# A change to a kernel

A Trainium2 kernel in raw Bass. Each change is traced through the code before it is run; then its result is given, and at the end why.

## The inputs

From the reference program:

~~~python
D_MODEL = 1024
BATCH = 1
SEQ = 256
DEPTH = 2
HEAD_DIM = 64
ROPE_THETA = 10000.0
A_Q_HEADS = 8
A_KV_HEADS = 2
A_WINDOW = 128
A_BLOCK = 128
B_Q_HEADS = 8
B_Q_RANK = 256
B_IDX_HEADS = 8
B_IDX_DIM = HEAD_DIM
B_TOPK_MAX = 256
B_QBLOCK = 128
C_HEADS = 16
C_BLOCK = 256
C_TOPK = 3
C_QCHUNK = 16
D_FF = 4 * D_MODEL
N_EVEN = (DEPTH + 1) // 2
N_ODD = DEPTH // 2
DN_ALPHA = (2 * DEPTH) ** 0.25
DN_BETA = (8 * DEPTH) ** -0.25
LN_EPS = 1e-5
RMS_EPS = 1e-6
AB_WIDTHS = (A_Q_HEADS * HEAD_DIM, A_KV_HEADS * HEAD_DIM, A_KV_HEADS * HEAD_DIM,
             B_Q_RANK, HEAD_DIM, HEAD_DIM, B_IDX_DIM, B_IDX_HEADS)
AB_IN_WIDTH = sum(AB_WIDTHS)
AB_MIX_WIDTH = (A_Q_HEADS + B_Q_HEADS) * HEAD_DIM
C_WIDTH = C_HEADS * HEAD_DIM
N_A_LAYERS = DEPTH // 2
N_B_LAYERS = DEPTH - N_A_LAYERS
HGRN_EXPAND = 128
HGRN_HEADS = D_MODEL // HGRN_EXPAND
HGRN_DK = HGRN_EXPAND
HGRN_DV = D_MODEL // HGRN_HEADS
HGRN_CHUNK = 64
MLA_HEADS = 16
MLA_NOPE = 128
MLA_ROPE = 64
MLA_V = 128
def setup_inputs(seed=0):
    out = dict(first_inputs(seed))
    for name, value in second_inputs(seed + 1).items():
        if name != "x":
            out[name + "_2"] = value
    return out
def setup_inputs(seed=0):
    import zlib
    import numpy as np
    out = dict(_drawn_inputs(seed))
    spreads = {}
    factors = {'ab_q_norm': 8.0,
     'ab_sinks': 6.295,
     'hgrn_norm_2': 3.351,
     'hgrn_g_norm_2': 4.693,
     'mla_norm_2': 8.0,
     'mla_q_norm_2': 8.0,
     'kv_in_norm_2': 8.0,
     'kv_norm_2': 8.0,
     'final_norm_2': 8.807,
     'mlp_norm_2': 4.258}
    for name, (base, spread) in spreads.items():
        noise = np.random.default_rng([zlib.crc32(name.encode()), seed]).standard_normal(out[name].shape)
        drawn = base * np.exp(spread * noise) if base else spread * noise
        out[name] = __import__('jax').numpy.asarray(drawn.astype(out[name].dtype))
    for name, factor in factors.items():
        out[name] = (out[name] * factor).astype(out[name].dtype)
    return out
~~~

## The kernel

This version passes the check below. Parts that the changes do not touch are left out, as marked.

~~~python
import math
import concourse.bass as bass
from concourse import mybir
from contextlib import ExitStack
D = 1024
SEQ = 256
P = 128
TT = SEQ // P
KT = D // P
HD = 64
D_FF = 4 * D
HEADS_A, KV_A, HEADS_B, HEADS_C = 8, 2, 8, 16
TOPK = min(256, SEQ // 4)
IDX_HEADS = 8
HG_HEADS = 8
# ... lines 16 to 23 left out
AB = 0
M0 = AB + 11
CU = M0 + 32
M1 = CU + 16
HG = M1 + 32
M2 = HG + 20
ML = M2 + 32
M3 = ML + 18
UNITS = M3 + 32
PAIRS = D_FF // 256
COL = {}
# ... lines 35 to 56 left out
ADAW = HTF + 2048
ADAC = ADAW + 3 * D
# ... lines 59 to 64 stand in the diff
    return A[:, at:at + 2 * D]
def two_block_kernel(nc, stream, ada_w, ada_b, x, x_t, pos, cols, ln_g, ln_b, sinks, g_norm, final_norm,
# ... lines 67 to 72 left out
    with ctx:
        def sb(name, shape, dt=f32):
            return ctx.enter_context(nc.sbuf_tensor(name, shape, dt))
        def sem(name):
            return ctx.enter_context(nc.semaphore(name))
# ... lines 78 to 84 left out
        A = sb("A", [P, ARENA])
        ident = sb("ident", [P, P])
        perm = sb("perm", [P, P])
        ones = sb("ones", [P, P])
# ... lines 89 to 94 left out
        silu_c = sb("silu_c", [P, KT])
# ... lines 96 to 112 left out
        B = [banks[:, i, :] for i in range(8)]
        def arena(at, *shape):
            n = 1
            for s in shape:
                n *= s
            v = A[:, at:at + n]
            if len(shape) == 2:
                v = v.rearrange("p (a b) -> p a b", a=shape[0])
            return v
        def two(v):
            return v.rearrange("p (a b) -> p a b", a=2)
        hTf = arena(HTF, KT, SEQ)
        cT_f = arena(HTF + 1024, 2, SEQ)
        ada_acc, gate_r = arena(ADAC, 3 * D), arena(GATE, D)
        ANGLES = SCR + 6 * D
        START_CONSTS = HTF + 3 * 512
        gate_bufs = [((0, 2), X[:, :, :].rearrange("p t d -> p (t d)")), ((2, 5), arena(ADAW, 3 * D)),
                     ((5, 7), arena(SCR + 2 * D, 2 * D)), ((7, 8), arena(HTF, D))]
        gate_w = [buf[:, D * i:D * i + D] for (k0, k1), buf in gate_bufs for i in range(k1 - k0)]
# ... lines 132 to 138 stand in the diff
        R_hi, R_lo = R[:, 0], R[:, 1]
        u_hi = [R[:, 0, 2 * i:2 * i + 2, :] for i in range(2)]
        u_lo = [R[:, 1, 2 * i:2 * i + 2, :] for i in range(2)]
        AB_QK = SCR
        AB_TOK = SCR + 16 * 256
# ... lines 144 to 150 left out
        C_V, C_QK = SCR, SCR + 2048
        C_TMP = C_QK + 4096
        H_Q, H_K, H_F, H_V, H_G, H_ST = 0, 2048, 4096, 6144, 8192, 10240
# ... lines 154 to 157 left out
        L_QN, L_KN, L_QR, L_KR, L_V = 2048, 6144, 10240, 12288, 12544
# ... lines 159 to 165 left out
        m8, iw = arena(AB_MASK + 192, 2, 8), arena(AB_MASK + 208, TT, IDX_HEADS)
# ... lines 167 to 169 left out
        raw_full = [sem(f"raw_full{i}") for i in range(SLOTS)]
        ld_start = [sem(f"ld_start{i}") for i in range(START_BUFS)]
        (hi_done, lo_done, unit_done, fill_done, fill_read, u_ready, v_step, y_done, y_read, rstd_ready,
# ... lines 173 to 178 stand in the diff
            "ld_fn"))
        (consts_ready, c_exp, ang_ready, trig_done, ada_used, gate_used, acc_zero, pool_zero, ada_col, col_ready, gate_ps, gate_read, turn_f,
         turn_ps, roped, s_done, max_done, exp_done, t_done, pt_done, pv_done, o_done) = map(sem, (
            "consts_ready", "c_exp", "ang_ready", "trig_done", "ada_used", "gate_used", "acc_zero", "pool_zero", "ada_col", "col_ready", "gate_ps",
            "gate_read", "turn_f", "turn_ps", "roped", "s_done", "max_done", "exp_done", "t_done", "pt_done", "pv_done",
            "o_done"))
        (ix_ps, ix_relu, ix_used, chosen, e_done, silu_done, lb_in, lb_exp, lv_ps, lv_used, s01_done, ho_ps, ho_sq, ho_read, sq_done, half_ready, staged, o_ready,
         out_ready, stored, duo_scores, duo_max, duo_exp, duo_diag, duo_turned, duo_probs, duo_out, duo_hi, duo_ready) = map(sem, (
# ... lines 187 to 191 left out
        def duo(g):
            buf = [A[:, HTF + 768 * (g % 2) + 384 * e:][:, 0:384] for e in range(2)]
            if g < 8:
# ... lines 195 to 197 left out
                q, k, mask, units = ((g, 4 + kv, "band", (AB + 1, AB + 2, AB + 5 + kv)) if g < 4 else
# ... lines 199 to 204 left out
            return dict(q=q, k=k, v=v, p=buf, diag=[q, k], mask="causal", units=(CU + j, CU + 4 + 2 * j, CU + 5 + 2 * j),
                        bank=0 if c == 6 else 4, to=[t_[:, c, :] for t_ in (R_hi, R_lo)])
        def head(n):
            pp = A[:, HTF + 384 * (n % 2):][:, 0:384], A[:, HTF + 768 + 384 * (n % 2):][:, 0:384]
            return dict(qk=[(tile_at(L_QN, n), tile_at(L_KN, n), 0, NOPE),
                            (tile_at(L_QR, n // 2), tile_at(L_KR, 0), 64 * (n % 2), ROPE)],
                        v=[A[:, L_V + 2 * D * t + 128 * n:][:, 0:128] for t in range(TT)], o=tile_at(L_QN, n), pp=pp,
                        units=(ML + 1, ML + 4) + ((ML + 3, ML + 5, ML + 6) if n < 8 else (ML + 7, ML + 8, ML + 9)))
        O_TILES = {"hg": [tile_at(H_F, j) for j in range(8)],
                   "la": [tile_at(L_QN, j) for j in range(8)], "lb": [tile_at(L_QN, 8 + j) for j in range(8)]}
        STAGE = {"hg": (HTF, HTF + 512), "la": (TURNED, TURNED), "lb": (HTF, HTF + 512)}
# ... lines 216 to 218 left out
        def fills(u, form, src, reader, dsts):
# ... lines 220 to 226 stand in the diff
            return [("rest", u)]
        def downs(u0, groups, after=None):
            s, n_ = [], len(groups)
            for j, g in enumerate(groups):
                if j < n_ - 2:
                    s += [("down", u0 + j, g, j == 0)] + (after or {}).get(j, []) + rest(u0 + j + SLOTS)
            return s + [("last", u0 + n_ - 2, groups[-2:])]
        def ab_steps():
# ... lines 235 to 242 left out
            s += rope(4) + [("gate_sum", 4, 2)] + rest(AB + 5)
# ... lines 244 to 250 stand in the diff
            s += fills(AB + 5, "T", "h", "rope", [AB_TMP]) + some(2) + rope(10)
            s += [("index", h) for h in range(3)] + rest(AB + 8)
            s += fills(AB + 6, "T", "h", "rope", [AB_TMP]) + some(2) + rope(0)
            s += [("index", h) for h in range(3, IDX_HEADS)] + rope(2) + rest(AB + 9)
            for i in range(8 + DUO_LAG):
                s += [("duo", i, 0, 8)]
                if i < TOPK // 16:
# ... lines 258 to 264 stand in the diff
            return s + downs(AB + 7, [0, 1, 2, 3], {0: whole(1, 6), 1: whole(1, 7)})
        def c_steps():
            s = []
            for j in range(4):
                s += fills(CU + j, "N", "h", "plain", [arena(C_V, TT, D)[:, :, 256 * j:256 * j + 256]])
# ... lines 270 to 304 left out
        def mla_steps():
# ... lines 306 to 322 left out
            s += fills(ML + 6, "T", "cq", "plain", [A[:, L_QN + 512 * i:][:, 0:512] for i in range(4)]) + rest(ML + 10)
            late = fills(ML + 7, "T", "ckv", "plain", [A[:, L_KN + 2048 + 512 * i:][:, 0:512] for i in range(4)])
            late += values(ML + 8, 1)
            late += fills(ML + 9, "T", "cq", "plain", [A[:, L_QN + 2048 + 512 * i:][:, 0:512] for i in range(4)])
            for n in range(MLA_HEADS + LAG):
                s += [("head", n)]
                take = 2 if n % 2 else 1
                s, late = s + late[:take], late[take:]
                if n in (3, 6, 8):
                    s += rest({3: ML + 11, 6: ML + 12, 8: ML + 13}[n])
                if n in (11, 13, 15, 17):
                    s += turn_pair("la", (n - 11) // 2)
            assert not late
            return s + downs(ML + 10, list(range(8)), {0: turn_pair("lb", 0) + turn_pair("lb", 1),
                                                       1: turn_pair("lb", 2) + turn_pair("lb", 3)})
        own = lambda name, at=0: (vec[:, COL[name] + at:COL[name] + at + KT], zero8)
        mod = (sc_c, bi_c)
        def bound(b, what, last_unit, sb_, second=None, lead=()):
# ... lines 341 to 354 stand in the diff
        def D_unit(u0, k):
            return u0 + (2 * k + 2 if k < PAIRS - 1 else 2 * PAIRS - 1)
# ... lines 357 to 359 left out
        def _(sp):
            def load(u, s):
                sp.dma_start(raw[:, s, :], stream[u]).then_inc(raw_full[s], 16)
            def load_start(k):
                if k >= START_BUFS:
                    sp.wait_ge(ada_used, adas_before(0, k - START_BUFS + 1))
                sp.dma_start(START_BUF(A, k), ada_w[0, k, :, 0:2 * D]).then_inc(ld_start[k % START_BUFS], 16)
# ... lines 367 to 382 left out
            for (k0, k1), buf in gate_bufs[:-1]:
                sp.dma_start(buf.rearrange("p (k n) -> p k n", n=D),
                             ada_w[0, k0:k1, :, 2 * D:3 * D].rearrange("k p n -> p k n")).then_inc(ld_gate, 16)
# ... lines 386 to 401 left out
        def _(pe):
            n = dict(fill=0, rope=0, turn=0, plain=0, e=0, pair=0, c=0, gates=0, y=0, norm=0, half=0, f=4, staged=0)
            held = {}
# ... lines 405 to 407 left out
            def claim(b):
                if b in held:
                    pe.wait_ge(*held[b])
# ... lines 411 to 420 left out
            def fill(u, part, parts, form, src, reader):
# ... lines 422 to 426 left out
                if u not in led:
# ... lines 428 to 430 left out
                    if u and src != "R":
                        pe.wait_ge(pair_ready, made[src])
# ... lines 433 to 439 left out
                    else:
                        for a in range(1 if form == "Th" else 2):
                            o = bank[:, 256 * a:256 * a + 256]
                            for k in range(kts):
# ... lines 444 to 447 left out
                                if form == "N":
                                    at = P * a
                                    last = mm3(o, hh[:, k, at:at + P], hl[:, k, at:at + P], wh[:, k, 0:256],
                                               wl[:, k, 0:256], k == 0, k == kts - 1)
                                else:
                                    at = 256 * part + P * a
# ... lines 454 to 461 left out
            def lead(units):
                for t in range(TT):
                    if t == 1:
                        groups(1)
                    for i, u in enumerate(units):
# ... lines 467 to 471 left out
                        for k in range(KT):
                            if i == 0 and k % 4 == 0:
                                pe.wait_ge(pair_ready, n["pair"] - 1 + k // 4)
                            at = P * t
# ... lines 476 to 594 left out
            def pv(k):
# ... lines 596 to 599 left out
                pt = h["pp"][1]
                pe.matmul(B[7][:, 0:P], pt[:, 0:P], h["v"][0], start=True, stop=True, skip_group_check=True)
# ... lines 602 to 608 stand in the diff
                        claim((f0 + kp) % 2)
                    else:
                        pe.wait_ge(fill_read, k + (p0 - 1))
                    pe.wait_ge(lo_done, u + 1)
                    wh = w_hi[:, s, :].rearrange("p (k n) -> p k n", k=KT)
                    wl = w_lo[:, s, :].rearrange("p (k n) -> p k n", k=KT)
                    for a in range(2):
                        for kt in range(KT):
                            if isinstance(k, int) and k == 0 and a == 0 and kt % 4 == 0:
                                pe.wait_ge(pair_ready, n["pair"] - 1 + kt // 4)
                            last = mm3(B[(f0 + kp) % 2][:, 256 * a:256 * a + 256],
                                       wh[:, kt, P * a:P * a + P], wl[:, kt, P * a:P * a + P],
                                       hT_hi[:, kt, :], hT_lo[:, kt, :], kt == 0, kt == KT - 1)
                    last.then_inc(unit_done, 1)
                def dn(k, kp, u, s, first=False):
                    pe.wait_ge(lo_done, u + 1)
                    pe.wait_ge(u_ready, PAIRS * m + k + 1)
                    down(u, s, u_hi[kp], u_lo[kp], first)
                for k in range(2):
                    up(k, k, T_unit(u0, k), T_unit(u0, k) % SLOTS)
                pe.wait_ge(y_read, n["y"])
                pe.wait_ge(gate_read, n["gates"])
                dn(0, 0, D_unit(u0, 0), D_unit(u0, 0) % SLOTS, first=True)
                with pe.Fori(0, LOOPS) as i:
                    for j in range(2):
                        ut, ud = T_unit(u0, 2 + j), D_unit(u0, 1 + j)
                        up(2 * i + (2 + j), j, 4 * i + ut, ut % SLOTS)
                        dn(2 * i + (1 + j), (1 + j) % 2, 4 * i + ud, ud % SLOTS)
                k = PAIRS - 2
                up(k, k % 2, T_unit(u0, k), T_unit(u0, k) % SLOTS)
# ... lines 639 to 644 stand in the diff
                          lambda: pe.wait_ge(u_ready, PAIRS * m + k + 1))
                n["fill"] += PAIRS
                n["plain"] += PAIRS
                for j in range(2):
                    held[(f0 + j) % 2] = (fill_read, n["plain"] - 1 + j)
            def gate(first=False):
                if n["y"]:
                    pe.wait_ge(y_read, n["y"] - 2)
                if first:
                    pe.wait_ge(gate_used, KT)
                acc = gate_r if first else ada_acc[:, 2 * D:3 * D]
                for h in range(2):
                    m = pe.matmul(B[4 + h][:, :], ones[:, :], acc[:, 512 * h:512 * h + 512], start=True, stop=True)
                m.then_inc(gate_ps, 1)
                n["gates"] += 1
            pe.wait_ge(consts_ready, 1)
            for step in STEPS:
# ... lines 662 to 664 left out
                elif kind == "finish":
                    pe.wait_ge(ada_used, adas_before(a[0], KT))
                    claim(3)
                    for j in range(2 * KT):
# ... lines 669 to 675 stand in the diff
                elif kind == "rope":
                    pe.wait_ge(turn_f, n["turn"] + 1)
# ... lines 678 to 681 left out
                    held[2] = (roped, n["turn"])
# ... lines 683 to 691 left out
                elif kind == "index":
                    h = a[0]
                    if h == 0:
                        pe.wait_ge(*ready[(AB + 3, 0)])
                        pe.wait_ge(*ready[(AB + 4, 1)])
                        pe.wait_ge(gate_read, n["gates"])
# ... lines 698 to 706 left out
                elif kind == "duo":
                    g, first, last = a
                    if g == first:
                        pe.wait_ge(gate_read, n["gates"])
                        if n["y"]:
                            pe.wait_ge(y_read, n["y"])
# ... lines 713 to 722 left out
                elif kind == "head":
                    k = a[0]
                    if k == 0:
                        pe.wait_ge(y_read, n["y"])
# ... lines 727 to 739 left out
                elif kind in ("down", "last"):
                    u, g = a[0], a[1]
                    if kind == "down" and a[2]:
                        if n["y"]:
                            pe.wait_ge(y_read, n["y"])
                        pe.wait_ge(gate_read, n["gates"])
# ... lines 746 to 761 left out
                        down_last(u, [rows_of(g_) for g_ in g], lambda: None)
# ... lines 763 to 768 stand in the diff
                            n["half"] += 1
# ... lines 770 to 782 stand in the diff
                        if l == 0:
                            pe.wait_ge(silu_done, 8)
                            if g == 0 and n["y"]:
                                pe.wait_ge(y_read, n["y"])
# ... lines 787 to 798 left out
                elif kind == "hg_out":
                    t = a[0]
                    if t == 0:
                        pe.wait_ge(lv_used, 2 * LEVELS)
                        pe.wait_ge(*ready[(HG + 11, 0)])
# ... lines 804 to 824 left out
        def _(act):
# ... lines 826 to 831 left out
            def ahead(u, i=0):
# ... lines 833 to 835 left out
                hi(4 * i + v if not isinstance(i, int) else v, v % SLOTS, i + (v // SLOTS + 1))
            def turned(b, j, scale, bias):
# ... lines 838 to 840 left out
                for i in range(4):
                    k = 4 * (j % 2) + i
                    ins = act.activation(hTf[:, k, P * t:P * t + P], B[b][:, P * i:P * i + P], ACT.Identity,
                                         scale=scale[:, k:k + 1], bias=bias[:, k:k + 1])
                ins.then_inc(pair_f, 1)
            def normalise(t, rms):
                n["rstd"] += 1
                act.wait_ge(rstd_ready, n["rstd"])
                bias = zero8[:, 0:1] if rms else nmr[:, t:t + 1]
                c = slice(512 * t, D)
                act.activation(N[:, t, c], X[:, t, c], ACT.Identity, scale=rstd[:, t:t + 1], bias=bias).then_inc(n_ready, 1)
            def load_ada(s, k, part, i=0):
                act.wait_ge(ada_used, adas_before(s, k - 1, part + 1) if isinstance(i, int) else
# ... lines 854 to 869 stand in the diff
                    if not (isinstance(k, int) and PAIRS * m + k < 2):
                        act.wait_ge(u_ready, k + (PAIRS * m - 1))
                    act.activation(u_f[:, kp, :], B[(f0 + kp) % 2][:, :], ACT.Relu).then_inc(fill_read, 1)
                relu(0, 0, T_unit(u0, 0))
                ahead(T_unit(u0, 0))
                relu(1, 1, T_unit(u0, 1))
                ahead(T_unit(u0, 1))
# ... lines 877 to 899 stand in the diff
            act.wait_ge(acc_zero, 1)
            act.dma_start(ada_acc[0:1, 0:2 * D], ada_b[0:1, 0:2 * D]).then_inc(ld_bias, 16)
            act.wait_ge(acc_zero, 2)
            act.dma_start(gate_r[0:1, :], ada_b[0:1, 2 * D:3 * D]).then_inc(ld_gate, 16)
# ... lines 904 to 906 left out
            for step in STEPS:
                kind, a = step[0], step[1:]
                if kind == "finish" and a[0] == 0:
                    act.wait_ge(ld_xt, 16)
                    act.wait_ge(col_ready, 1)
                    for j in range(4):
                        for k in (2 * j, 2 * j + 1):
                            ins = act.activation(hTf[:, k, :], hTf[:, k, :], ACT.Identity, scale=sc_c[:, k:k + 1],
                                                 bias=bi_c[:, k:k + 1])
# ... lines 916 to 919 left out
                    act.dma_start(buf, ada_w[0, k0, :, 2 * D:3 * D]).then_inc(ld_gate, 16)
                elif kind == "angles":
                    act.wait_ge(ang_ready, 1)
                    for i, dst in enumerate((sinT, cosT)):
# ... lines 924 to 936 stand in the diff
                        ada_begin(1)
                elif kind == "begin":
                    ada_begin(a[0])
                elif kind == "fill":
                    u, part, parts, form, src, reader, dst = a
# ... lines 942 to 948 left out
                    if u == ML + 5 and part == 0:
# ... lines 950 to 1043 left out
                elif kind == "turn":
# ... lines 1045 to 1052 left out
                    at = STAGE[name][j % 2]
                    act.activation(A[:, at:at + 512], B[j][:, :], ACT.Copy).then_inc(pair_f, 1)
                elif kind == "rows":
# ... lines 1056 to 1062 left out
                    act.dma_start(rows[:, 0, :], ln_g[layer, j].partition_broadcast(P)).then_inc(ld_row, 16)
                    act.dma_start(rows[:, 1, :], ln_b[layer, j].partition_broadcast(P)).then_inc(ld_row, 16)
                elif kind == "final_row":
                    act.wait_ge(pair_turned, n["pair"] - 4)
                    act.dma_start(rows[:, 0, :], final_norm.partition_broadcast(P)).then_inc(ld_fn, 16)
                elif kind == "down":
                    ahead(a[0])
                elif kind == "bound":
                    b, what, last_unit, scales, second, _ = a
                    rms = b >= 4
                    act.wait_ge(pair_ready, n["pair"])
                    def square(t):
                        if what == "lnrms":
                            act.wait_ge(x_ready, TT * n["x"] + t + 1)
                        for h in range(2):
                            if what != "lnrms":
                                act.wait_ge(y_read, 4 * b + 2 * t + h + 1)
# ... lines 1080 to 1082 left out
                    if what == "lnrms":
# ... lines 1084 to 1086 left out
                        rms = True
                    for t in range(TT):
                        if b >= 4 and t == 0:
                            square(t)
                        normalise(t, rms)
# ... lines 1092 to 1101 left out
                            ahead(last_unit - 1 + t)
                    SECOND = second
# ... lines 1104 to 1110 stand in the diff
                    act.dma_start(gn_r, g_norm.partition_broadcast(P)).then_inc(ld_gn, 16)
                    act.dma_start(cosT[:, :], rope_2[:, 0, :]).then_inc(ld_rope2, 16)
# ... lines 1113 to 1139 left out
        def _(v):
# ... lines 1141 to 1198 left out
            def ada(s, k, part):
                c = slice(D * part, D * part + D)
# ... lines 1201 to 1207 stand in the diff
                    v.wait_ge(ada_used, adas_before(s, k - 1, part + 1))
# ... lines 1209 to 1216 stand in the diff
                    v.wait_ge(v_step, step + 1)
                    if u_free is not None:
                        v.wait_ge(unit_done, u_free + 1)
                    v.tensor_copy(u_hi[kp], two(u_f[:, kp, :])).then_inc(v_step, 1)
                    v.wait_ge(v_step, step + 2)
# ... lines 1222 to 1227 stand in the diff
                    zero_acc()
# ... lines 1229 to 1234 stand in the diff
                        low_ahead(T_unit(u0, 2 + j), i)
# ... lines 1236 to 1247 stand in the diff
                    st += 2
                    if s_ada:
                        for part in range(3):
                            ada(s_ada, KT - PAIRS + k, part)
                    if T_unit(u0, k) + SLOTS < UNITS:
                        low_ahead(T_unit(u0, k))
                    if k < PAIRS - 1 and D_unit(u0, k - 1) + SLOTS < UNITS:
                        low_ahead(D_unit(u0, k - 1))
                n["step"], n["plain"] = st, p0 + PAIRS
# ... lines 1257 to 1260 left out
            link(v.memset(ones[:, :], 1.0))
            v.wait_ge(c_exp, 1)
            link(v.tensor_scalar(tmp_c[:, 0, :], silu_c[:, :], 1.0, None, ALU.add))
            link(v.reciprocal(tmp_c[:, 1, :], tmp_c[:, 0, :]))
            link(v.tensor_tensor(silu_c[:, :], tmp_c[:, 1, :], vec[:, 0:KT], ALU.mult))
# ... lines 1266 to 1271 left out
            v.memset(gate_r, 0.0).then_inc(acc_zero, 1)
# ... lines 1273 to 1296 left out
            def finish(s):
# ... lines 1298 to 1302 left out
                else:
# ... lines 1304 to 1308 left out
                    v.tensor_tensor(bi_c[:, :], tmp_c[:, 1, :], shift, ALU.add).then_inc(col_ready, 1)
            for step in STEPS:
# ... lines 1311 to 1321 left out
                elif kind == "gate_sum":
                    v.wait_ge(ld_gate, 16 * (len(gate_bufs) + 1))
                    for i, k in enumerate(a[1:]):
                        v.scalar_tensor_tensor(out=gate_r, in0=gate_w[k], scalar=silu_c[:, k:k + 1], in1=gate_r,
# ... lines 1326 to 1334 stand in the diff
                    n["plain"] += reader == "plain"
                    if reader == "plain":
                        n["u"][u] = n["plain"]
                    if reader in ("silu", "forget", "gate"):
# ... lines 1339 to 1342 left out
                        if reader == "silu":
                            v.scalar_tensor_tensor(out=dst, in0=e, scalar=1.0, in1=dst, op0=ALU.add,
                                                   op1=ALU.mult).then_inc(silu_done, 1)
                        elif reader == "gate":
                            link(v.scalar_tensor_tensor(out=dst, in0=two(e), scalar=1.0, in1=dst, op0=ALU.add,
# ... lines 1348 to 1353 left out
                        else:
# ... lines 1355 to 1359 left out
                            v.tensor_scalar(k, f, -1.0, 1.0, ALU.mult, ALU.add).then_inc(silu_done, 1)
                elif kind == "rope":
# ... lines 1362 to 1379 left out
                    v.tensor_tensor(d, d, tb, ALU.add).then_inc(roped, 1)
# ... lines 1381 to 1435 left out
                elif kind == "duo":
# ... lines 1437 to 1449 left out
                    if g < last:
                        b, at = 2 * (g % 2), duo(g)["bank"]
# ... lines 1452 to 1483 left out
                elif kind == "turn":
                    name, j = a
                    at, c = STAGE[name][j % 2], slice(2 * j, 2 * j + 2)
                    split(two(A[:, at:at + 512]), *(t_[:, c, :] for t_ in TURN_TO[name]))
                elif kind == "bound":
# ... lines 1489 to 1494 stand in the diff
                                v.wait_ge(unit_done, last_unit + 1)
# ... lines 1496 to 1498 left out
                            if b < 4:
                                ins = v.tensor_tensor(N[:, t, c], y[:, :], gate_r[:, c], ALU.mult)
                            else:
                                ins = v.tensor_tensor(X[:, t, c], y[:, :], X[:, t, c], ALU.add)
                            ins.then_inc(y_read, 1)
                            n["y"] += 1
                            v.wait_ge(y_read, n["y"])
                            if b < 4:
                                link(v.scalar_tensor_tensor(out=X[:, t, c], in0=X[:, t, c], scalar=ALPHA, in1=N[:, t, c],
                                                            op0=ALU.mult, op1=ALU.add))
                            if b < 4 or t == 1:
                                (link if h else mark)(v.bn_stats(bn[:, t, h, :], X[:, t, c]))
                    def half(rms):
# ... lines 1512 to 1531 left out
                    def affine(t):
# ... lines 1533 to 1536 left out
                        v.tensor_tensor(X[:, t, :], X[:, t, :], rows[:, 1, :], ALU.add).then_inc(x_ready, 1)
# ... lines 1538 to 1566 left out
                    for t in range(TT if what != "lnrms" else 0):
# ... lines 1568 to 1578 left out
                        if t == 1 and what in ("ln", "rms") and not lead:
                            split_tile(0, hT_hi, hT_lo)
                    if what == "final":
                        v.wait_ge(half_ready, n["half"])
                        v.wait_ge(ld_fn, 16)
                        for t in range(TT):
                            normalised()
                            v.tensor_tensor(N[:, t, :], N[:, t, :], rows[:, 0, :], ALU.mult).then_inc(out_ready, 1)
# ... lines 1587 to 1594 left out
                        n["n"] += TT
                    if what != "final":
# ... lines 1597 to 1603 stand in the diff
                    l0, l1 = vec[:, COL["lb"]:COL["lb"] + KT], vec[:, COL["lb"] + KT:COL["lb"] + 2 * KT]
                    link(v.tensor_tensor(tmp_c[:, 2, :], l0, l1, ALU.max))
# ... lines 1606 to 1608 left out
                    link(v.tensor_tensor(tmp_c[:, 0, :], tmp_c[:, 2, :], tmp_c[:, 3, :], ALU.add))
                    link(v.reciprocal(tmp_c[:, 1, :], tmp_c[:, 0, :]))
                    link(v.tensor_tensor(lb_c[:, 0, :], tmp_c[:, 2, :], tmp_c[:, 1, :], ALU.mult))
                    link(v.tensor_scalar(lb_c[:, 1, :], lb_c[:, 0, :], -0.5, 0.5, ALU.mult, ALU.add))
                    link(v.tensor_scalar(lb_c[:, 0, :], lb_c[:, 0, :], 0.5, 0.5, ALU.mult, ALU.add))
# ... lines 1614 to 1646 left out
                elif kind == "hg_out":
                    t = a[0]
                    o = A[:, H_F:H_F + 2048].rearrange("p (h t v) -> p h t v", h=HG_HEADS, t=TT)[:, :, t, :]
                    gate = arena(H_G, TT, D)[:, t, :].rearrange("p (h v) -> p h v", h=HG_HEADS)
# ... lines 1651 to 1662 left out
                    v.tensor_tensor(o, o, gate, ALU.mult).then_inc(o_ready, 1)
def kernel(**inputs):
# ... lines 1665 to 1674 left out
    def mlp(w1, w2):
        up, dn = wide(w1), tall(w2)
        order = [up[0]]
        for k in range(1, PAIRS):
            order += [up[k], dn[k - 1]]
        return np.stack(order + [dn[PAIRS - 1]])
# ... lines 1681 to 1749 left out
~~~

## The check

Each version is built for the chip and then run in the instruction-level simulator with its race detector on. The run must end, and the outputs must be finite and agree with the reference within bounds. A version can fail by a data race, a semaphore race, a deadlock, NaN or inf, wrong values, a read of memory that it has not written, or a refusal by the build. The simulator fills memory that was never written with NaN and refuses most reads of bytes that still belong to an earlier tile. The race detector takes semaphore waits and drains, with what follows from them, as order. Queue order serves between TensorE's matmuls and transposes, except in the row-tile case below; on another engine it does not order a compute instruction's write after an earlier compute instruction's read, whatever the distance. It also counts as data races, when nothing orders them, two engines on one PSUM bank and 32-partition quadrant, reads included; two matmuls from different row tiles of one tiling mode into one bank and quadrant; and two Pool instructions in which different Q7 cores both read or both write the same 16 partitions, the cores being counted from each operand's start partition. A wait on an engine's compute instruction covers its earlier compute instructions. Most reads of SBUF or PSUM bytes last written under another tensor's name are refused, padding included.

## Change 1, to the kernel above

~~~diff
--- before.py
+++ after.py
@@ -59,6 +59,7 @@
 GATE = ADAC + 3 * D
 SCR = GATE + D
 ARENA = SCR + 7424
+SUMS = (2, 2, 3, 2)
 START_BUFS = 4
 def START_BUF(A, k):
     at = (ADAW, SCR, SCR + 2 * D, SCR + 4 * D)[k % START_BUFS]
@@ -132,7 +133,8 @@
         def ada_part(part):
             return arena(ADAW + D * part, D)
         def adas_before(s_, k=0, part=0):
-            return (2 * KT + 3 * KT * (s_ - 1) if s_ else 0) + (3 if s_ else 2) * k + part
+            return KT * (0, 2, 4, 7)[s_] + SUMS[s_] * k + part
+        late_w = [arena(SCR + 5120 + D * i, D) for i in range(2)]
         N = arena(SCR, TT, D)
         rows = arena(SCR + 2048, 2, D)
         u_f = arena(SCR + 4096, 2, 512)
@@ -173,6 +175,8 @@
          n_ready, pair_turned, pair_f, pair_ready, x_ready) = map(sem, (
             "hi_done", "lo_done", "unit_done", "fill_done", "fill_read", "u_ready", "v_step", "y_done", "y_read",
             "rstd_ready", "n_ready", "pair_turned", "pair_f", "pair_ready", "x_ready"))
+        ld_late = [sem(f"ld_late{i}") for i in range(2)]
+        late_used, late_bias, late_zero = map(sem, ("late_used", "late_bias", "late_zero"))
         ld_adas = [sem(f"ld_ada{i}") for i in range(3)]
         (ld_const, ld_row, ld_gate, ld_level, ld_bias, ld_sink, ld_vec, ld_pos, ld_x, ld_xt, ld_gn, ld_rope2, ld_fn) = map(sem, (
             "ld_const", "ld_row", "ld_gate", "ld_level", "ld_bias", "ld_sink", "ld_vec", "ld_pos", "ld_x", "ld_xt", "ld_gn", "ld_rope2",
@@ -220,7 +224,7 @@
             return [("fill", u, i, len(dsts), form, src, reader, d) for i, d in enumerate(dsts)]
         LAG, DUO_LAG = 3, 2
         def whole(s_, k):
-            return [("ada", s_, k, part) for part in range(3)]
+            return [("ada", s_, k, part) for part in range(SUMS[s_])]
         def turn_pair(name, j):
             return [("turn", name, j)]
         def rest(u):
@@ -244,7 +248,7 @@
             f = fills(AB + 4, "T", "cq_ab", "rope", [AB_TMP] * 4)
             s += [f[0]] + rope(6) + rest(AB + 6) + [("gate_sum", 5, 3), f[1]] + rope(12) + [("gate_sum", 6, 4), f[2]]
             s += rope(14) + rest(AB + 7) + [("gate_sum", 7, 7), f[3]] + rope(8) + [("gate0",)]
-            ada_parts = [("ada", 1, k, part) for k in range(6) for part in range(3)]
+            ada_parts = [("ada", 1, k, part) for k in range(6) for part in range(2)]
             def some(n_):
                 taken, ada_parts[:] = ada_parts[:n_], ada_parts[n_:]
                 return taken
@@ -258,7 +262,7 @@
                     s += [("topk",)] * 2
                 if i == TOPK // 16 - 1:
                     s += [("chosen",)]
-                s += some(1 if i < TOPK // 16 else 2)
+                s += some(1)
                 if i == 6:
                     s += rest(AB + 10)
             s += some(len(ada_parts)) + [("rows", 0, 0)]
@@ -341,14 +345,14 @@
             return [("bound", b, what, last_unit, sb_, second, lead)]
         STEPS = [("start",), ("finish", 0)] + ab_steps()
         STEPS += [("finish", 1)] + bound(0, "ln", AB + 10, mod) + [
-            ("gate", 1), ("rows", 0, 1), ("mlp", 0, M0, 2)]
+            ("rows", 0, 1), ("mlp", 0, M0, 2, 1)]
         STEPS += [("finish", 2)] + bound(1, "ln", M0 + 31, mod, lead=(CU, CU + 1)) + [("gate", 2)] + c_steps()
         STEPS += [("finish", 3)] + bound(2, "ln", CU + 15, mod) + [
-            ("gate", 3), ("rows", 1, 1), ("mlp", 1, M1, None)]
+            ("rows", 1, 1), ("mlp", 1, M1, None, 3)]
         STEPS += bound(3, "lnrms", M1 + 31, own("hgrn"), lead=(HG, HG + 1)) + hg_steps()
-        STEPS += bound(4, "rms", HG + 19, own("mlp")) + [("mlp", 2, M2, None)]
+        STEPS += bound(4, "rms", HG + 19, own("mlp")) + [("mlp", 2, M2, None, None)]
         STEPS += bound(5, "rms", M2 + 31, own("kv_in"), own("mla"), lead=(ML,)) + mla_steps()
-        STEPS += bound(6, "rms", ML + 17, own("mlp", 8)) + [("final_row",), ("mlp", 3, M3, None)]
+        STEPS += bound(6, "rms", ML + 17, own("mlp", 8)) + [("final_row",), ("mlp", 3, M3, None, None)]
         STEPS += bound(7, "final", M3 + 31, None)
         def T_unit(u0, k):
             return u0 + (2 * k - 1 if k else 0)
@@ -602,7 +606,7 @@
                 pe.matmul(B[7][:, P:2 * P], pt[:, P:2 * P], h["v"][0], start=True, stop=False, skip_group_check=True)
                 pe.matmul(B[7][:, P:2 * P], pt[:, 2 * P:3 * P], h["v"][1], start=False, stop=True,
                           skip_group_check=True).then_inc(pv_done, 1)
-            def mlp(m, u0):
+            def mlp(m, u0, s_gate):
                 f0, p0 = n["fill"], n["plain"]
                 def up(k, kp, u, s):
                     if isinstance(k, int) and k < 2:
@@ -639,6 +643,13 @@
                 dn(k - 1, (k - 1) % 2, D_unit(u0, k - 1), D_unit(u0, k - 1) % SLOTS)
                 k = PAIRS - 1
                 up(k, k % 2, T_unit(u0, k), T_unit(u0, k) % SLOTS)
+                if s_gate:
+                    pe.wait_ge(late_used, KT * (m + 1))
+                    for h in range(2):
+                        mm = pe.matmul(B[2 + h][:, :], ones[:, :], gate_r[:, 512 * h:512 * h + 512], start=True, stop=True)
+                    mm.then_inc(gate_ps, 1)
+                    n["gates"] += 1
+                    held[3] = (gate_read, n["gates"])
                 weights(D_unit(u0, k))
                 pe.wait_ge(u_ready, PAIRS * m + k)
                 down_last(D_unit(u0, k - 1), [(u_hi[j], u_lo[j]) for j in ((k - 1) % 2, k % 2)],
@@ -669,7 +680,7 @@
                         m = pe.matmul(B[3][:, j:j + 1], ada_acc[:, P * j:P * j + P], ones[:, 0:1], start=True, stop=True)
                     m.then_inc(ada_col, 1)
                     held[3] = (col_ready, a[0] + 1)
-                elif kind == "gate0" or kind == "gate" and a[0] == 2:
+                elif kind in ("gate0", "gate"):
                     gate(kind == "gate0")
                 elif kind == "fill":
                     fill(*a[0:6])
@@ -763,6 +774,7 @@
                 elif kind == "bound":
                     b, what, _, _, second, units = a
                     n["y"] += 2 * TT
+                    pe.wait_ge(gate_read, n["gates"])
                     if what != "final":
                         if what == "lnrms":
                             n["norm"] += TT
@@ -770,13 +782,11 @@
                         groups(0)
                         if units:
                             lead(units)
-                        elif b < 3:
-                            gate()
-                        if not units:
+                        else:
                             groups(1)
                         made["h"] = n["pair"]
                 elif kind == "mlp":
-                    mlp(a[0], a[1])
+                    mlp(a[0], a[1], a[3])
                 elif kind == "level":
                     l = a[0]
                     for g in range(2):
@@ -854,16 +864,21 @@
                             3 * i + adas_before(s, k - 1, part + 1))
                 src = ada_w[s, k + i] if isinstance(i, int) else ada_w[s, i + k]
                 act.dma_start(ada_part(part), src[:, D * part:D * part + D]).then_inc(ld_adas[part], 16)
+            def load_late(s, k, used, i=0):
+                act.wait_ge(late_used, used)
+                src = ada_w[s, k] if isinstance(i, int) else ada_w[s, i + k]
+                at = k if isinstance(i, int) else 0
+                act.dma_start(late_w[at], src[:, 2 * D:3 * D]).then_inc(ld_late[at], 16)
             def ada_begin(s):
                 if s == 1:
                     act.wait_ge(pool_zero, 1)
                 else:
                     act.wait_ge(acc_zero, s + 1)
                 act.dma_start(ada_acc[0:1, :], ada_b[s:s + 1, :]).then_inc(ld_bias, 16)
-                for part in range(3):
+                for part in range(SUMS[s]):
                     act.wait_ge(ada_used, adas_before(s))
                     act.dma_start(ada_part(part), ada_w[s, 0, :, D * part:D * part + D]).then_inc(ld_adas[part], 16)
-            def mlp(m, u0, s_ada):
+            def mlp(m, u0, s_ada, s_gate):
                 f0 = n["fill"]
                 def relu(k, kp, u):
                     act.wait_ge(unit_done, u + 1)
@@ -877,23 +892,39 @@
                 ahead(D_unit(u0, 0))
                 if s_ada:
                     ada_begin(s_ada)
+                if s_gate:
+                    act.wait_ge(late_zero, m + 1)
+                    act.dma_start(gate_r[0:1, :], ada_b[s_gate:s_gate + 1, 2 * D:3 * D]).then_inc(late_bias, 16)
+                    for k in range(2):
+                        load_late(s_gate, k, KT * m)
                 with act.Fori(0, LOOPS) as i:
                     for j in range(2):
                         relu(2 * i + (2 + j), j, 4 * i + T_unit(u0, 2 + j))
                         ahead(T_unit(u0, 2 + j), i)
                         ahead(D_unit(u0, 1 + j), i)
                         if s_ada and j == 0:
-                            for part in range(3):
+                            for part in range(SUMS[s_ada]):
                                 load_ada(s_ada, 1, part, i)
+                        if s_gate and j == 0:
+                            load_late(s_gate, 2, i + (KT * m + 2), i)
                 for k in (PAIRS - 2, PAIRS - 1):
                     relu(k, k % 2, T_unit(u0, k))
                     ahead(T_unit(u0, k))
                     if k < PAIRS - 1:
                         ahead(D_unit(u0, k - 1))
                         if s_ada:
-                            for part in range(3):
+                            for part in range(SUMS[s_ada]):
                                 load_ada(s_ada, KT - 1, part)
+                if s_gate:
+                    gate_rows(2)
                 n["fill"] += PAIRS
+            def gate_rows(b):
+                act.wait_ge(gate_ps, n["gates"] + 1)
+                act.wait_ge(y_read, 4 * n["gates"]) if n["gates"] else None
+                for h in range(2):
+                    ins = act.activation(gate_r[:, 512 * h:512 * h + 512], B[b + h][:, :], ACT.Identity, bias=ones[:, 0:1])
+                ins.then_inc(gate_read, 1)
+                n["gates"] += 1
             act.dma_start(sink_r[:, :], sinks.partition_broadcast(P)).then_inc(ld_sink, 16)
             act.wait_ge(ld_vec, 16)
             act.activation(silu_c[:, :], vec[:, 0:KT], ACT.Exp, scale=-1.0).then_inc(c_exp, 1)
@@ -924,13 +955,7 @@
                         ins = act.activation(dst[:, :], arena(ANGLES + SEQ * (2 + i), SEQ), ACT.Sin)
                     ins.then_inc(trig_done, 1)
                 elif kind in ("gate", "gate0"):
-                    act.wait_ge(gate_ps, n["gates"] + 1)
-                    act.wait_ge(y_read, 4 * n["gates"]) if n["gates"] else None
-                    for h in range(2):
-                        ins = act.activation(gate_r[:, 512 * h:512 * h + 512], B[4 + h][:, :], ACT.Identity,
-                                             bias=ones[:, 0:1])
-                    ins.then_inc(gate_read, 1)
-                    n["gates"] += 1
+                    gate_rows(4)
                     if n["gates"] == 1:
                         act.dma_start(X[:, :, :], x.rearrange("(t p) d -> p t d", p=P)).then_inc(ld_x, 16)
                     if n["gates"] == 1:
@@ -1104,7 +1129,7 @@
                     if a[0] < 4:
                         n["x"] += 1
                 elif kind == "mlp":
-                    mlp(a[0], a[1], a[2])
+                    mlp(a[0], a[1], a[2], a[3])
                 elif kind == "hg_start":
                     act.wait_ge(pair_ready, n["pair"])
                     act.dma_start(A[:, H_E:H_E + LEVELS * P], consts[:, 4 * P:]).then_inc(ld_level, 16)
@@ -1201,7 +1226,7 @@
                 if s == 0 and part == 0:
                     v.wait_ge(ld_start[k % START_BUFS], 16 * (k // START_BUFS + 1))
                 if s:
-                    v.wait_ge(ld_adas[part], 16 * (KT * (s - 1) + k + 1))
+                    v.wait_ge(ld_adas[part], 16 * ((0 if part == 2 else KT * (s - 1)) + k + 1))
                 if k == 0:
                     v.wait_ge(ld_bias, 16 * (s + 1))
                 else:
@@ -1209,8 +1234,16 @@
                 w = ada_part(part) if s else START_BUF(A, k)[:, c]
                 v.scalar_tensor_tensor(out=ada_acc[:, c], in0=w, scalar=silu_c[:, k:k + 1], in1=ada_acc[:, c],
                                        op0=ALU.mult, op1=ALU.add).then_inc(ada_used, 1)
-            def mlp(m, u0, s_ada):
+            def mlp(m, u0, s_ada, s_gate):
                 p0, st = n["plain"], n["step"]
+                def late(k, used, i=0):
+                    at = k if isinstance(i, int) else 0
+                    col = silu_c[:, k:k + 1] if isinstance(i, int) else silu_c[:, bass.ds(i + k, 1)]
+                    loads = 16 * (7 * m + 1) if at == 0 else 16 * (m + 1)
+                    v.wait_ge(ld_late[at], loads if isinstance(i, int) else 16 * i + (loads + 16))
+                    v.wait_ge(late_used, used)
+                    v.scalar_tensor_tensor(out=gate_r, in0=late_w[at], scalar=col, in1=gate_r,
+                                           op0=ALU.mult, op1=ALU.add).then_inc(late_used, 1)
                 def square(k, kp, step, u_free):
                     v.wait_ge(fill_read, k + (p0 + 1))
                     v.tensor_tensor(u_f[:, kp, :], u_f[:, kp, :], u_f[:, kp, :], ALU.mult).then_inc(v_step, 1)
@@ -1222,6 +1255,8 @@
                     v.tensor_tensor(u_lo[kp], two(u_f[:, kp, :]), u_hi[kp], ALU.subtract).then_inc(u_ready, 1)
                 def low_ahead(u, i=0):
                     low(4 * i + (u + SLOTS), u % SLOTS)
+                if s_gate:
+                    v.memset(gate_r, 0.0).then_inc(late_zero, 1)
                 square(0, 0, st, None)
                 square(1, 1, st + 2, None)
                 if s_ada:
@@ -1229,6 +1264,10 @@
                     v.wait_ge(ld_bias, 16 * (s_ada + 1))
                 for u in range(u0, u0 + 3):
                     low_ahead(u)
+                if s_gate:
+                    v.wait_ge(late_bias, 16 * (m + 1))
+                    for k in range(2):
+                        late(k, KT * m + k)
                 with v.Fori(0, LOOPS) as i:
                     for j in range(2):
                         square(2 * i + (2 + j), j, 4 * i + (st + 4 + 2 * j), 4 * i + D_unit(u0, j))
@@ -1236,12 +1275,14 @@
                         if s_ada and j == 0:
                             for part in range(3):
                                 c = slice(D * part, D * part + D)
-                                v.wait_ge(ld_adas[part], 16 * i + 16 * (KT * (s_ada - 1) + 1))
+                                v.wait_ge(ld_adas[part], 16 * i + 16 * ((0 if part == 2 else KT * (s_ada - 1)) + 1))
                                 v.wait_ge(ada_used, 3 * i + adas_before(s_ada))
                                 v.scalar_tensor_tensor(out=ada_acc[:, c], in0=ada_part(part),
                                                        scalar=silu_c[:, bass.ds(i, 1)], in1=ada_acc[:, c],
                                                        op0=ALU.mult, op1=ALU.add).then_inc(ada_used, 1)
                         low_ahead(D_unit(u0, 1 + j), i)
+                        if s_gate and j == 1:
+                            late(2, i + (KT * m + 2), i)
                 st += 4 + 4 * LOOPS
                 for k in (PAIRS - 2, PAIRS - 1):
                     square(k, k % 2, st, D_unit(u0, k - 2))
@@ -1326,9 +1367,8 @@
                                                op0=ALU.mult, op1=ALU.add).then_inc(gate_used, 1)
                         v.wait_ge(gate_used, a[0] + i + 1)
                 elif kind in ("gate", "gate0"):
-                    n["gates"] += 1
-                    v.wait_ge(gate_ps, n["gates"])
-                    if n["gates"] == 3:
+                    if kind == "gate":
+                        v.wait_ge(gate_ps, a[0] + 1)
                         zero_acc()
                 elif kind == "fill":
                     u, part, parts, form, src, reader, dst = a
@@ -1489,6 +1529,8 @@
                     b, what, last_unit, _, second, lead = a
                     if b == 0:
                         v.wait_ge(ld_x, 16)
+                    if b < 4:
+                        v.wait_ge(gate_read, b + 1)
                     def residual(t, halves=(0, 1)):
                         for h in halves:
                             if (t, h) == (1, 1):
@@ -1597,7 +1639,7 @@
                         for u in (last_unit + SLOTS - 1, last_unit + SLOTS):
                             low(u, u % SLOTS)
                 elif kind == "mlp":
-                    mlp(a[0], a[1], a[2])
+                    mlp(a[0], a[1], a[2], a[3])
                 elif kind == "hg_start":
                     v.wait_ge(ld_level, 16)
                     link(v.tensor_copy(level_m[:, :, :], arena(H_E, LEVELS, P)))
~~~

### Trace

1. The hunks, in order.
   - `SUMS = (2, 2, 3, 2)` gives the number of modulation parts per sum. `adas_before` is rebased on it.
   - `late_w` is two [P, 1024] buffers at SCR+5120 and SCR+6144.
   - New semaphores are `ld_late[0..1]`, `late_used`, `late_bias` and `late_zero`.
   - `whole` and `ada_parts` drop part 2 for sums 1 and 3. `some(1)` changes only the spread.
   - STEPS drops gates 1 and 3. `mlp` gains `s_gate` (1 for m=0, 3 for m=1).
   - PE `mlp` adds two matmuls into banks 2 and 3. PE `gate` now serves only `gate0` and gate 2. PE `bound` waits on `gate_read`.
   - ACT gets `load_late`, a shorter `ada_begin`, and `gate_rows(b)`.
   - DVE gets `late`, a memset of `gate_r`, a wait on `gate_read`, a new `ld_adas` count, and no `gate_ps` wait at `gate0`.

2. Counts of `ada_used`. The bases are KT*(0, 2, 4, 7) = 0, 16, 32, 56. The sums hold 8*2=16, 8*2=16, 8*3=24 and 8*2=16, ending at 16, 32, 56 and 72, so each base equals the previous end. The first trip of s=1, k=1, part 0 waits for 16+0+1=17, which the k=0, part 0 use reaches. The loop in `mlp` still uses `3 * i`; only s=2 passes through it, and SUMS[2]=3.

3. `ld_adas[2]` now has loads only from s=2, and the base 0 with k+1 matches. Parts 0 and 1 have 8 loads each for s=1, so s=2 starts at 8+1 and s=3 at 16+1. These agree. The bodies of `c_steps` that request s=3 are partly left out; `whole(3, k)` would emit two parts.

4. Accumulator clears. `acc_zero` reaches 2 at the start, 3 in `mlp` 0 (s_ada=2) and 4 at gate 2. `ada_begin(3)` waits for 4. At gate 2 DVE waits `gate_ps >= a[0] + 1` = 3, and the increments are gate0, `mlp` 0, gate 2, so PE's read of `ada_acc` is over. In `mlp` 0 the clear follows PE's column reads, because `col_ready` comes out of DVE's `finish`, after `ada_col`. The bias DMA that still writes `ada_acc[0:1, 2D:3D]` for s=1 is covered by DVE's `ld_bias` wait at k=0.

5. Who may still be reading `gate_r` when DVE does `v.memset(gate_r, 0.0)`? In bound 0 the readers are DVE's own `tensor_tensor(N..., gate_r)`. Queue order would not do for a write after a read, but each is followed by `v.wait_ge(y_read, n["y"])`. PE's gate0 read precedes `gate_ps`, then ACT's `gate_read`, for which bound 0 waits. For m=1 bound 2 gives the same chain with `gate_read >= 3`. The old contents are safely dead.

6. The bias: ACT waits `late_zero >= m + 1`, then writes row 0 by DMA with `late_bias`; DVE waits 16*(m+1) before its first `late`. The partitions other than 0 hold zero from the memset. `ones` as the stationary operand sums across partitions, so each row receives bias plus the total. `gate_rows` adds 1 through `bias=ones[:, 0:1]`, as before.

7. Late loads by hand, with PAIRS=16 and loop trips covering k=2..13 in twos, so LOOPS=6.
   - m=0: loads k=0 and k=1 go out with late_used>=0 into slots 0 and 1.
   - Trip i=0: ACT waits late_used>=2 and loads k=2 to slot 0. Trip 3 waits 5 and loads k=5. Trip 5 waits 7 and loads k=7.
   - DVE waits 16 on each slot for k=0 and 1; trip 0 waits 0+32, trip 3 waits 80, trip 5 waits 112.
   - Slot 0 has 1+6=7 loads, so m=1 starts at 16*(7+1)=128, as `16 * (7 * m + 1)` gives. Slot 1 has one load per block.
   - `silu_c[:, bass.ds(i + 2, 1)]` walks columns 2..7.
   Every `late` waits for the previous `late_used`, so the accumulation in `gate_r` is ordered. The Trainium skill warns that when two in-flight DMAs share a semaphore, one's increments can fill the count waited for from the other; reloading slot 0 waits for the use of its prior load, so only one is outstanding.

8. Can the loads stall the loop? ACT at trip i does relu and `ahead` for j=0, then waits late_used >= i+2+8m. That needs DVE's `late` of trip i-1 at j=1, whose load and relus ACT issued in trip i-1. For trip 0 DVE needs relus 0 and 1, three `ahead` units and the first loads, all issued before ACT's loop. DVE's trip-i `late` sits at j=1, after ACT's j=0 load. No wait points backward.

9. Does `late_w` overlap live bytes? It covers SCR+5120 to SCR+7168; `u_f` is SCR+4096 to SCR+5120, `rows` ends at SCR+4096, and ARENA ends at SCR+7424. Attention scratch there is dead by `mlp`: ACT has waited on `unit_done` of MLP units, covering earlier PE reads, and on `late_zero`, covering DVE's earlier work. Later writers: PE waits late_used 8(m+1) before `gate_ps`, ACT waits on that, and DVE waits on `gate_read`. The exact AB_MASK and C layouts are left out, but the printed phase uses give nothing live there.

10. Banks 2 and 3. `up` uses banks 0 and 1; the y sums begin at bank 4, as the old gate's `y_read` wait implies. Earlier readers of banks 2 and 3 (among them rope, column sums and transposes) lie before `pair_ready`, for which PE waited in `up`. Afterward only `held[3]` is set; is bank 2 unguarded? The next PE step is `finish` 2, which claims 3 and writes `B[3]`, then `bound`, which now starts with `pe.wait_ge(gate_read, n["gates"])`. After m=1 it is directly bound 3. Bank 2 is therefore closed by the bound wait. Each matmul fills 512 fp32, one bank.

11. Gate numbering and end-of-block waits. PE waits late_used 8 or 16, emits `gate_ps` 2 or 4; ACT waits for n+1 = 2 or 4 and y_read 4 or 12, both already reached by bounds 0 and 2. ACT has issued relu 15 beforehand, so PE's last downs and DVE's last squares proceed. DVE in bound b waits `gate_read >= b + 1`: 1, 2, 3, 4. Formerly the wait came through PE's downs; this line now supplies it.

12. The dropped DVE wait at `gate0`: DVE's reads of the gate weights each end in a `gate_used` wait, and `gate_r` is next written much later (step 5). The other reader of that count, `n["gates"] == 3`, was replaced along with it.

13. Weighed together, no printed line leaves an access unordered or a count short. The riskiest new access is the reuse of `gate_r` and banks 2 and 3 inside the MLP; `v.wait_ge(gate_read, b + 1)` and PE's wait at `bound` close it. The remaining doubt is in the left-out scratch layout and `c_steps`. The forecast is a pass.

Verdict before the run: it passes the check (chance of passing: 80 in 100).

### Result

The version passed the check. It also gave the right result on a Trainium2 chip.

## Why change 1 passed

A near version failed with a data race:

~~~text
RaceCondition: Single-core race (core 0)
READ(A) without proper synchronization with prior op WRITE(A) which is Activation instruction #233, but this READ is only synchronized with Activation instructions through #232.
Prior Instruction I-6717 : ACT Activation wait:S[y_read]>=4 out=[dt.float32@A_set+8192:[[16640, 128], [1, 512]]] in=[dt.float32@banks_set+1024:[[4096, 128], [1, 512]], dt.float32@ones_set:[[128, 128], [1, 1]], 1, 0] func=ActivationFunctionType.Identity 
[cut]
~~~

From that version to this one:

~~~diff
--- before.py
+++ after.py
@@ -1530,4 +1530,6 @@
                     if b == 0:
                         v.wait_ge(ld_x, 16)
+                    if b < 4:
+                        v.wait_ge(gate_read, b + 1)
                     def residual(t, halves=(0, 1)):
                         for h in halves:
~~~

The weakest place is the read of `gate_r` in `residual`: `v.tensor_tensor(N[:, t, c], y[:, :], gate_r[:, c], ALU.mult)` on VectorE reads what ScalarE's `gate_rows` writes. The old gate 1 and 3 rows were ready before the MLP's first down: PE's `pe.wait_ge(gate_read, n["gates"])` before its first down made them precede the `unit_done` on which VectorE waits.

Now `gate_rows(2)` runs after the last relus. PE issues its last downs after the gate matmuls without waiting for `gate_read`; its new waits, at `bound` and through `held[3]` at `finish` 2, come after them. So `unit_done` no longer implies that `gate_r` is complete. `v.wait_ge(gate_read, b + 1)` supplies the order: the increments are gate0, MLP 0, gate 2, MLP 1, so bounds 0 to 3 need 1 to 4.

The near version lacks that pair of lines. Its message names the ScalarE write from `banks_set+1024`, which is bank 2, into A at 8192, which is `gate_r`'s first half, with `S[y_read]>=4`: the `gate_rows(2)` of MLP 0. The reader is not named; it is likely the bound 1 product, synchronized only through ScalarE #232, one short of #233. The rule that decides, as the check states it, is that semaphore waits and drains, with what follows from them, give order.

The trace in hindsight. Step 11 decided it: `gate_read >= b + 1` gives 1, 2, 3, 4, and it says that this wait replaces the order that came through PE's downs.

Step 12, "`gate_r` is next written much later", is false: ScalarE's `gate_rows(4)` for `gate0` writes it next, ordered by PE's `pe.wait_ge(gate_used, KT)` and then `gate_ps`.

Step 9, "C layouts are left out", is false in part: `C_V`, `C_QK` and `C_TMP` are printed, at SCR, SCR+2048 and SCR+6144.

Step 9 on AB_MASK, step 10 on earlier bank readers and the y banks, and step 3 on `c_steps` rested on left-out lines; the pass settles them for this run in the simulator.

To carry over. When a producer on one engine is moved later in a phase, check whether the semaphore its reader waits on still follows the producer's completion; an old wait that carried the order indirectly may now fire first.
